# A change to a kernel

A Trainium2 kernel in raw Bass. Each change is traced through the code before it is run; then its result is given, and at the end why.

## The inputs

From the reference program:

~~~python
D_MODEL = 2048
BATCH = 1
SEQ = 256
DEPTH = 1
SSM_WIDTH = D_MODEL // 2
SSM_GROUP = 16
SSM_GROUPS = SSM_WIDTH // SSM_GROUP
SSM_STATE = 64
ATTN_WIDTH = D_MODEL - SSM_WIDTH
HEAD_DIM = 128
N_HEADS = ATTN_WIDTH // HEAD_DIM
DILATED_BRANCHES = ((128, 1), (512, 4), (2048, 16))
FFN_HIDDEN = ((8 * D_MODEL + 3 * 256 - 1) // (3 * 256)) * 256
IN_PROJ_WIDTH = SSM_WIDTH + 3 * ATTN_WIDTH
N_MOD = 6
DT_MIN = 1e-3
DT_MAX = 1e-1
NORM_EPS = 1e-6
MASK_VALUE = -1e30
DEPTH_2 = 2
GRID_W = 64
CTX_LEN = 256
ROPE_THETA = 10000.0
Q_BLOCK = 128
LN_EPS = 1e-6
RMS_EPS = 1e-6
A_HEADS = 8
A_Q_LORA = 768
A_KV_LORA = 512
A_NOPE = 128
A_ROPE = 64
A_V = 128
A_SCALE = (A_NOPE + A_ROPE) ** -0.5
B_HEADS = 8
B_KV_HEADS = 2
B_GROUP = B_HEADS // B_KV_HEADS
B_HEAD_DIM = 128
B_SCALE = B_HEAD_DIM ** -0.5
A_WIDTH = A_HEADS * A_V
B_WIDTH = B_HEADS * B_HEAD_DIM
ATTN_WIDTH_2 = A_WIDTH + B_WIDTH
C_EXPAND = 2
C_WIDTH = C_EXPAND * D_MODEL
C_GROUPS = 16
N_EVEN = (DEPTH_2 + 1) // 2
def setup_inputs(seed=0):
    out = dict(first_inputs(seed))
    for name, value in second_inputs(seed + 1).items():
        if name != "x":
            out[name + "_2"] = value
    return out
def setup_inputs(seed=0):
    import zlib
    import numpy as np
    out = dict(_drawn_inputs(seed))
    spreads = {}
    factors = {'norm1_w': 8.0,
     'ssm_a_re': 64.0,
     'ssm_a_im': 64.0,
     'ssm_log_dt': 64.0,
     'ssm_b_re': 64.0,
     'ssm_b_im': 64.0,
     'ssm_c_re': 64.0,
     'ssm_c_im': 64.0,
     'q_norm_w': 8.0,
     'k_norm_w': 8.0,
     'norm2_w': 8.0,
     'ctx_2': 8.0,
     'c_ctx_2': 5.682,
     'ada_b_2': 8.0,
     'ln_b_2': 4.135,
     'w_in_attn_2': 3.416,
     'wq_b_2': 8.0,
     'q_lora_norm_2': 8.0,
     'kv_lora_norm_2': 8.0,
     'wkv_b_2': 5.081,
     'q_norm_b_2': 24.734,
     'k_norm_b_2': 26.119,
     'w_out_attn_2': 3.517}
    for name, (base, spread) in spreads.items():
        noise = np.random.default_rng([zlib.crc32(name.encode()), seed]).standard_normal(out[name].shape)
        drawn = base * np.exp(spread * noise) if base else spread * noise
        out[name] = __import__('jax').numpy.asarray(drawn.astype(out[name].dtype))
    for name, factor in factors.items():
        out[name] = (out[name] * factor).astype(out[name].dtype)
    return out
~~~

## The kernel

This version passes the check below. Parts that the changes do not touch are left out, as marked.

~~~python
from contextlib import ExitStack
import numpy as np
import concourse.bass as bass
from concourse import mybir
P = 128
D = 2048
S = 256
TT = S // P
KT = D // P
CW = 512
F32 = mybir.dt.float32
F32R = mybir.dt.float32r
# ... lines 13 to 39 left out
COLS = {}
_o = 0
for _n, _w in (("c", 16), ("c2", 16), ("cctx", 16), ("n1", 16), ("n2", 16), ("bada", 96), ("bada2", 96), ("qn", 1),
               ("kn", 1), ("ssmd", 8), ("ql", 6), ("kvl", 4), ("are", 32), ("aim", 32), ("ldt", 32), ("slope", 8)):
    COLS[_n] = slice(_o, _o + _w)
    _o += _w
NCOLS = _o
def at(n, per=0, i=None):
    return n if i is None else i * per + n
class Chain:
    def __init__(self, eng, sem):
        self.eng, self.sem, self.n, self.i, self.lo, self.per, self.n0 = eng, sem, 0, None, 0, 0, 0
# ... lines 52 to 54 left out
    def wait(self):
        if self.i is None:
# ... lines 57 to 60 left out
        self.i, self.lo, self.per, self.n0 = i, lo, per, self.n
# ... lines 62 to 65 left out
def program(nc, dram, out):
    ctx = ExitStack()
    sem_names = {}
    def sem(name):
        if name not in sem_names:
            sem_names[name] = ctx.enter_context(nc.semaphore(name))
        return sem_names[name]
# ... lines 73 to 80 left out
    araw = sb(ctx, "araw", [P, 4, 2, CW])
    condz = sb(ctx, "cond_windows", [P, 2, KT, 35])
    sel = sb(ctx, "select", [P, 2, 8])
    powers = sb(ctx, "powers", [P, 2, CW])
# ... lines 85 to 92 left out
    ones = sb(ctx, "ones", [P, P])
    cols = sb(ctx, "cols", [P, NCOLS])
    cond = sb(ctx, "cond", [P, 48])
    modc = sb(ctx, "modc", [P, 192])
    modx = sb(ctx, "modx", [P, 32])
# ... lines 98 to 104 left out
    psum = ctx.enter_context(nc.psum_tensor("psum", [P, 8, CW], F32))
# ... lines 106 to 123 left out
    s_acc, s_red, s_mod = sem("ada_ops"), sem("ada_reduced"), sem("mod_ready")
    s_slot = [sem(f"ada_slot_landed{j}") for j in range(8)]
    s_zc, s_aused, s_condz, s_sel = sem("cond_windows_zero"), sem("ada_round_used"), sem("cond_windows_ready"), sem("select_ready")
# ... lines 127 to 131 left out
    def load(sp, u, src, w=CW, per=0, i=None):
        kn = src.shape[1]
        if i is not None or u >= RING:
            sp.wait_ge(s_lo, at(u - RING + 1, per, i))
        sp.dma_start(raw[:, u % RING, 0:kn, 0:w], src).then_inc(s_raw[u % RING], 16)
    def high(act, u, w=CW, kn=2, per=0, i=None):
        act.wait_ge(s_raw[u % RING], 16 * (u // RING + 1) + (16 if u >= U_AIN + UPC else 0))
        if i is not None or u >= SPLITS:
            act.wait_ge(s_mm, at(u - SPLITS + 1, per, i))
        nc.scalar.copy(whi[:, u % SPLITS, 0:kn, 0:w], raw[:, u % RING, 0:kn, 0:w]).then_inc(s_hi, 1)
    def low(dve, u, w=CW, kn=2, per=0, i=None):
        dve.wait_ge(s_hi, at(u + 1, per, i))
        if i is not None or u >= SPLITS:
# ... lines 145 to 147 left out
    def multiply(pe, u, tiles, kt, last_kt, w=CW, kn=2, per=0, i=None, first_kt=0):
# ... lines 149 to 158 left out
    def multiply_turned(pe, u, kt, bank):
        pe.wait_ge(s_lo, u + 1)
        for k in range(2):
            for f in range(4):
                o = psum[:, bank + f // 2, f % 2 * S:(f % 2 + 1) * S]
                h, lw = (w[:, u % SPLITS, k, f * P:(f + 1) * P] for w in (whi, wlo))
                nc.tensor.matmul(o, h, hh[:, kt + k], start=(kt + k == 0 and f % 2 == 0), stop=False)
                nc.tensor.matmul(o, lw, hh[:, kt + k], start=False, stop=False)
                ins = nc.tensor.matmul(o, h, hl[:, kt + k], start=False, stop=(kt + k == KT - 1 and f % 2 == 1))
# ... lines 168 to 196 stand in the diff
            n = r // 8
            st = next(k for k, (p0, np_, v) in enumerate(PE_SETS) if p0 <= n < p0 + np_)
            p0, np_, vectors = PE_SETS[st]
            if r == 8 * p0:
                if st == 0:
                    pe.wait_ge(s_condz, 4)
                elif SET_BANKS[st][0] == SET_BANKS[st - 1][1]:
                    pe.wait_ge(s_mcol, st)
                else:
# ... lines 206 to 212 stand in the diff
                    kt, g = (2 * r + e) % 16, 2 * half + e
                    ins = nc.tensor.matmul(psum[32 * g:32 * g + 32, SET_BANKS[st][0]],
                                           condz[:, vectors - 1, kt, 3 - pi:35 - pi],
                                           slot(2 * r + e)[0][:, half * CW:(half + 1) * CW], start=(pi == 0 and kt < 2),
                                           stop=(pi == np_ - 1 and kt >= 14), tile_position=(0, 32 * g))
            ins.then_inc(s_aused, 1)
    def set_rounds(st):
        return 8 * (PE_SETS[st][0] + PE_SETS[st][1])
    def set_row_act(act, st):
        act.wait_ge(s_aused, set_rounds(st))
# ... lines 223 to 225 left out
    def set_turn_pe(pe, st):
# ... lines 227 to 230 left out
        np_, vectors = PE_SETS[st][1:]
# ... lines 232 to 235 left out
                ins = nc.tensor.matmul(o[:, 4 * half + j], arow[:, j * P:(j + 1) * P], sel[:, half, 0:n],
                                       start=True, stop=True)
        ins.then_inc(s_atr, 1)
    def set_store_dve(dve, st):
        p0, np_, vectors = PE_SETS[st]
        c0, n = 8 * PE_PAIRS[p0], 8 * np_
# ... lines 242 to 251 stand in the diff
        elif q < 36:
# ... lines 253 to 298 stand in the diff
        for t in range(TT):
            for c in range(4):
                ch(nc.vector.bn_stats(stat[:, t, c], src[:, t, c * CW:(c + 1) * CW]))
        norm_rest_dve(dve, ch, k, src, xn, rms)
    def norm_rest_dve(dve, ch, k, src, xn, rms, beside=None):
# ... lines 304 to 318 left out
        for cs in (slice(0, CW), slice(CW, D)):
            for t in range(TT):
                if rms:
                    ins = nc.vector.tensor_scalar(xn[:, t, cs], src[:, t, cs], rstd[:, t], None, ALU.mult)
                else:
                    ins = nc.vector.tensor_scalar(xn[:, t, cs], src[:, t, cs], mv[:, t, 0:1], rstd[:, t],
# ... lines 325 to 363 left out
    def gate_dve(dve, k, col0, diag, r0=0, r1=4):
        for r in range(r0, r1):
# ... lines 366 to 368 left out
            for j in range(4):
                c = col0 + 4 * r + j
                ins = nc.vector.tensor_scalar(diag[:, r % 2, j * P:(j + 1) * P], ident[:], modc[:, c:c + 1], None,
                                              ALU.mult)
            ins.then_inc(s_diag, 1)
    def gate_pe(pe, k, diag, bank=6, r0=0, r1=4):
        for r in range(r0, r1):
# ... lines 376 to 379 left out
            nc.tensor.matmul(psum[:, bank], ones[:], diag[:, r % 2], start=True, stop=True).then_inc(s_grow, 1)
# ... lines 381 to 385 left out
    arawf = araw[:].rearrange("p a b c -> p (a b c)")
# ... lines 387 to 394 left out
    powf = powers[:].rearrange("p a b -> p (a b)")
# ... lines 396 to 401 left out
    ct = [v.rearrange("p (r g d c) -> p r g d c", r=2, g=16, d=4) for v in (xf, arawf)]
# ... lines 403 to 409 left out
    count = xf[:, 512:1024].rearrange("p (t s) -> p t s", t=TT)
# ... lines 411 to 427 left out
    s_mh, s_ones = sem("minus_half"), sem("ones")
# ... lines 429 to 434 left out
    def ssm_params_dve(dve, ch):
# ... lines 436 to 439 left out
        are, aim = cols[:, COLS["are"]], cols[:, COLS["aim"]]
# ... lines 441 to 536 left out
    def ssm_params_act(act):
        act.wait_ge(s_const, 16)
        nc.scalar.activation(small[0], cols[:, COLS["ldt"]], ACT.Exp).then_inc(s_fun, 1)
# ... lines 540 to 589 left out
    def skip_act(act):
        for i in range(4):
            for pp in range(4):
                ins = nc.scalar.copy(d4[32 * i:32 * i + 32, pp::4], cols[32 * pp:32 * pp + 32, COLS["ssmd"]])
# ... lines 594 to 608 left out
    def u4_part(copy, b, pp):
        for i in range(4):
            src = psum[32 * pp:32 * pp + 32, 4:6].rearrange("p b (f m i) -> p b f m i", f=2, i=4)[:, :, :, :, i]
            ins = copy(u4(b)[32 * i:32 * i + 32, :, pp::4], src)
# ... lines 613 to 740 left out
    def a1_turn_pe(pe, h, i=None):
# ... lines 742 to 744 left out
        if i is not None or h >= 1:
# ... lines 746 to 750 left out
    def a1_qkT_act(act, h, i=None):
        act.wait_ge(s_qc, 1)
        act.wait_ge(s_qkt, at(h + 1, 1, i))
        if i is not None or h >= 1:
            act.wait_ge(s_sc, at(h, 1, i))
        nc.scalar.activation(qkT[:, 0], psum[:, 2, 0:S], ACT.Copy, scale=qcol[:, 0:1])
        nc.scalar.activation(qkT[:, 1], psum[:, 2, S:2 * S], ACT.Copy, scale=cols[:, COLS["kn"]]).then_inc(s_qkT, 1)
    def a1_scores_pe(pe, h, i=None):
        pe.wait_ge(s_qkT, at(h + 1, 1, i))
        if i is not None or h >= 1:
# ... lines 761 to 765 left out
    def a1_max_dve(dve, ch, h, i=None):
        dve.wait_ge(s_sc, at(h + 1, 1, i))
        if i is not None or h >= 1:
            dve.wait_ge(s_pt, at(h, 1, i))
        sl = cols[:, bass.ds(at(COLS["slope"].start + h, 1, i), 1)]
# ... lines 771 to 776 left out
    def a1_exp_act(act, h, i=None):
        act.wait_ge(s_mx, at(h + 1, 1, i))
        for t in range(TT):
            ins = nc.scalar.activation(prob[:, t], prob[:, t], ACT.Exp, bias=neg[:, t:t + 1])
        ins.then_inc(s_ex, 1)
    def a1_prob_dve(dve, ch, h, i=None):
        dve.wait_ge(s_ex, at(h + 1, 1, i))
        ch(nc.vector.tensor_tensor(prob, prob, count, ALU.mult))
# ... lines 785 to 788 left out
    def a1_pturn_pe(pe, h, i=None):
# ... lines 790 to 792 left out
        if i is not None or h >= 1:
            pe.wait_ge(s_pT, at(h, 1, i))
        for kt in range(2):
# ... lines 796 to 799 left out
    def a1_pT_act(act, h, i=None):
        act.wait_ge(s_pt, at(h + 1, 1, i))
        if i is not None or h >= 1:
            act.wait_ge(s_pv, at(h, 1, i))
        nc.scalar.copy(probT, psum[:, 0].rearrange("p (k s) -> p k s", k=2)).then_inc(s_pT, 1)
    def a1_pv_pe(pe, h, i=None):
        pe.wait_ge(s_pT, at(h + 1, 1, i))
        if i is not None or h >= 1:
# ... lines 808 to 868 left out
    def glu_dve(dve):
        for n in range(5):
            if n < 4:
                dve.wait_ge(s_gt, n + 1)
                v = yT[:, 2 * n:2 * n + 2]
                nc.vector.tensor_tensor(v, v, psum[:, 4 + n % 2].rearrange("p (a b) -> p a b", a=2),
                                        ALU.mult).then_inc(s_gy, 1)
            if n >= 1:
# ... lines 877 to 883 stand in the diff
                load(sp, u0 + j, w_rows(w, 2 * order[j % UPC], 2)[:, :, bass.ds(at(c0 + (j // UPC) * CW, 2 * CW, i), CW)],
                     per=2 * UPC, i=i)
        if peel:
            step(None)
        for i in range(int(peel), steps):
            step(i)
    def pairs_act(act, u0, steps, evac, beside=None):
        def step(i, first=False, beside=None):
            for j in range(2 * UPC):
                if evac and j % UPC == 3 and not (first and j == 3):
# ... lines 894 to 897 left out
        step(None, True)
        if beside:
            step(1)
            step(2, beside=beside)
        for i in range(3 if beside else 1, steps):
            step(i)
        if evac:
            evac(act, 2 * steps - 1, 0, None)
    def pairs_dve(dve, u0, steps, evac=None, ch=None, ch_per=0, before_last=None):
        def step(i, first=False):
            for j in range(2 * UPC):
                if evac and j % UPC == 3 and not (first and j == 3):
                    evac(dve, j // UPC - 1, 2, i)
                if first and u0 == U_OUT and j < 7:
                    continue
                g = 7 if u0 == U_OUT else 6
                if i is None and j in (g, g + 1):
                    gate_dve(dve, 0 if u0 == U_OUT else 2, 32 if u0 == U_OUT else 128, diag, j - g + 2, j - g + 3)
                low(dve, u0 + j, per=2 * UPC, i=i)
        step(None, True)
        for i in range(1, steps):
            step(i)
# ... lines 920 to 923 left out
    def pairs_pe(pe, u0, steps, s_ev, b0=0, beside=None):
        def step(i, first=False, beside=None):
            for j in range(2 * UPC):
                c = j // UPC
                if j % UPC == 0 and not first:
# ... lines 929 to 932 left out
        step(None, True)
        if beside:
            step(1)
            step(2, beside=beside)
        for i in range(3 if beside else 1, steps):
            step(i)
# ... lines 939 to 946 left out
    def in_load(sp, n):
        c = IN_ORDER[n // UPC]
        load(sp, U_IN + n, w_rows(dram["w_in"][0], 2 * (n % UPC), 2)[:, :, c * CW:(c + 1) * CW])
# ... lines 950 to 956 left out
    def glu_load(sp, n):
        c, j = n // 4, n % 4
        load(sp, U_GLU + n, w_rows(dram["ssm_w_glu"][0], 2 * j, 2)[:, :, c * CW:(c + 1) * CW])
    def in_sp(sp):
        for n in range(8 * UPC):
# ... lines 962 to 965 left out
            if n == 48:
                sp.wait_ge(s_y, 1)
                sp.dma_start(dist, dram["dist"].rearrange("(t p) s -> p t s", p=P)).then_inc(s_dist, 16)
                sp.dma_start(count, dram["count"].rearrange("(t p) s -> p t s", p=P)).then_inc(s_dist, 16)
# ... lines 970 to 972 left out
        slots_sp(sp, 64, 72)
        for n in range(3, 8):
            glu_load(sp, n)
        slots_sp(sp, 72, 104)
# ... lines 977 to 1152 left out
    def in_dve(dve, ch):
        for n in range(44):
            if n < 8:
                turn_dve(dve, 0, h32, mscale, modc[:, 0:16], n, n + 1)
# ... lines 1157 to 1227 left out
    def out_sp(sp):
        for n in range(4 * UPC):
            load(sp, U_OUT + n, w_rows(dram["w_out"][0], 2 * (n % UPC), 2)[:, :, (n // UPC) * CW:(n // UPC + 1) * CW])
            if n == 3:
                sp.wait_ge(s_pr, 8)
                sp.dma_start(x[:], dram["x"][0].rearrange("(t p) n -> p t n", p=P)).then_inc(s_x, 16)
            if n < 28:
                slots_sp(sp, 104 + 2 * n, 106 + 2 * n)
    def out_pe(pe):
        for n in range(4 * UPC):
# ... lines 1238 to 1245 left out
            if n in (4, 5, 7, 8):
                r = (4, 5, 7, 8).index(n)
# ... lines 1248 to 1255 left out
    def out_act(act):
        for n in range(7, 4 * UPC):
            if n in (7, 8, 10, 11):
                r = (7, 8, 10, 11).index(n)
# ... lines 1260 to 1264 left out
    def gated(dve, ch, c, per, i, u0, dst, src, scale, s_ev, row, mixed_tmp, b0=0):
# ... lines 1266 to 1273 left out
        nc.vector.scalar_tensor_tensor(out=dst[:, :, cs], in0=src[:, :, cs], scalar=scale, in1=mixed_tmp,
                                       op0=ALU.mult, op1=ALU.add).then_inc(s_ev, 1)
        dve.wait_ge(s_ev, at(c + 1, per, i))
        for t in range(TT):
            ch(nc.vector.bn_stats(stat[:, t, at(c, per, i)], dst[:, t, cs]))
# ... lines 1279 to 1285 left out
    ffn_slots = sb(f2, "ffn_slots", [P, 4, 2 * CW])
# ... lines 1287 to 1291 left out
    lng = sb(f, "lng", [P, D])
# ... lines 1293 to 1295 left out
    ADA24 = (0, 2, 5, 7, 9, 11, 13, 15)
    BANK = (0, 4, 0, 4)
    class Hidden:
        def __init__(self, name, u0, wg, wu, wd, gcol, ucol, steps, fourier):
            self.u0, self.wg, self.wu, self.wd, self.gcol, self.ucol = u0, wg, wu, wd, gcol, ucol
            self.steps, self.fourier = steps, fourier
# ... lines 1302 to 1308 left out
        def used(self, c, j):
            return (self.u0 + j + 1) if isinstance(c, int) and c == 0 else c * 24 + (self.u0 - 8 + j + 1)
    def hidden_sp(sp, H, c, q=None, perq=0, lo=0):
        n = 24 if not isinstance(c, int) or c > 0 else 16
        before = (c - 1) * CW if isinstance(c, int) else sp.snap((c - 1) * CW)
        for j in range(n):
            if j < 16:
                w, col = ((H.wg, H.gcol), (H.wu, H.ucol))[j // 8]
                src = w_rows(w, 2 * (j % 8), 2)[:, :, bass.ds(before + (CW + col), CW)]
            else:
                jj = j - 16
                rows = H.wd.rearrange("(k p) n -> k p n", p=P)[bass.ds(4 * (c - 1) + 2 * (jj % 2), 2)]
                src = rows.rearrange("k p n -> p k n")[:, :, (jj // 2) * CW:(jj // 2 + 1) * CW]
            load(sp, src=src, **H.unit(c, j))
            if not H.fourier and c == 0 and j == 15:
                sp.wait_ge(s_oev, 4)
# ... lines 1325 to 1338 stand in the diff
        sp.dma_start(dft[:, :, 0:129], table[:, :, 0:129]).then_inc(s_dft, 16)
        sp.dma_start(dft[:, :, 129:256], table[:, :, 257:384]).then_inc(s_dft, 16)
        sp.dma_start(dft2[:], dram["dft2"].rearrange("(t p) n -> p t n", p=P)).then_inc(s_dft, 16)
        sp.dma_start(lng[:], dram["ln_g_2"][1].partition_broadcast(P)).then_inc(s_rows, 16)
        sp.dma_start(lnb[:], dram["ln_b_2"][1].partition_broadcast(P)).then_inc(s_rows, 16)
    def hidden_end_sp(sp, H):
        c = H.steps
        for jj in range(8):
            src = w_rows(H.wd, 4 * (c - 1) + 2 * (jj % 2), 2)[:, :, (jj // 2) * CW:(jj // 2 + 1) * CW]
            load(sp, H.u0 + 24 * c - 8 + jj, src)
    def hidden_high_act(act, H, c, r):
        act.wait_ge(H.a, c)
        if r == 0:
            act.wait_ge(s_mm, H.used(c, -1))
        nc.scalar.copy(hidh[:, 2 * r:2 * r + 2], hid4[:, 2 * r:2 * r + 2]).then_inc(H.h, 1)
    def hidden_low_dve(dve, H, c, r):
        dve.wait_ge(H.h, c * 2 + (r - 1))
        if r == 0:
            dve.wait_ge(s_mm, H.used(c, -1))
        nc.vector.tensor_tensor(hidl[:, 2 * r:2 * r + 2], hid4[:, 2 * r:2 * r + 2],
                                hidh[:, 2 * r:2 * r + 2].bitcast(F32), ALU.subtract).then_inc(H.l, 1)
    def hidden_silu_act(act, H, c):
        act.wait_ge(s_mm, H.used(c, 7))
# ... lines 1362 to 1376 left out
    def hidden_act(act, H, c):
        first = isinstance(c, int) and c == 0
        if first:
            turn_act(act, 4 if H.fourier else 1, h32, hh, 0, 4)
            high(act, **H.unit(c, 4))
        for j in range(4 if first else 0, 16 if first else 24):
            if not first:
                for r in range(2):
                    if j == PARTS_AT[H.fourier][r]:
# ... lines 1386 to 1388 left out
            if not H.fourier and c == 9:
                if j == 2:
                    set_row_act(act, 3)
                if j in (14, 16, 20, 22):
                    r = (14, 16, 20, 22).index(j)
                    gate_act(act, 1, row2, 7, r, r + 1)
            if not H.fourier and c == 10 and j in range(6, 21, 2):
                turn_act(act, 2, h32, ch_h, j // 2 - 3, j // 2 - 2)
            if H.fourier and c == 6 and j in (14, 16, 20, 22):
                r = (14, 16, 20, 22).index(j)
                gate_act(act, 3, row2, 7, r, r + 1)
            if H.fourier and j == 23:
                hidden_store_act(act, H, c)
            if not first or j > 4:
                high(act, **H.unit(c, j))
            if first and 5 <= j < 9:
                turn_act(act, 4 if H.fourier else 1, h32, hh, j - 1, j)
        if H.fourier and first:
            hidden_store_act(act, H, c)
    def hidden_end_act(act, H):
# ... lines 1409 to 1411 left out
        for jj in range(8):
            high(act, H.u0 + 24 * c - 8 + jj)
    def hidden_up_dve(dve, H, c):
        dve.wait_ge(s_mm, H.used(c, 15))
        later = not isinstance(c, int) or c >= 1
        if H.fourier:
# ... lines 1418 to 1444 left out
    def hidden_add_dve(dve, H, c, n):
        dve.wait_ge(s_mm, H.used(c, 17 + 2 * n))
        o = xacc[:, :, n * CW:(n + 1) * CW]
        nc.vector.tensor_tensor(o, o, psum[:, BANK[n]:BANK[n] + 2], ALU.add).then_inc(H.dv, 1)
    def first_turn_dve(dve, H, r0, r1):
        if H.fourier:
            turn_dve(dve, 4, h32, mscale, modc[:, 144:160], r0, r1)
        else:
            turn_dve(dve, 1, h32, mscale, modc[:, 48:64], r0, r1)
    def hidden_dve(dve, H, c, q=None, perq=0, lo=0):
        first, second = (isinstance(c, int) and c == v for v in (0, 1))
        n = 16 if first else 24
        if first:
            first_turn_dve(dve, H, 0, 3)
            if H.fourier:
                low(dve, H.u0 + 3)
            first_turn_dve(dve, H, 3, 4)
        for j in range(4 if first else 0, n):
            if not first:
                for r in range(2):
                    if j == PARTS_AT[H.fourier][r]:
                        hidden_low_dve(dve, H, c, r)
                if second and j == 3 and not H.fourier:
                    hidden_up_dve(dve, H, 0)
                if not second and j in (1, 3):
                    hidden_add_dve(dve, H, c - 1, 2 + j // 2)
                if H.fourier and j == 7:
                    hidden_product_dve(dve, H, c - 1)
                if j == 19:
                    hidden_up_dve(dve, H, c)
# ... lines 1475 to 1480 stand in the diff
                        gate_dve(dve, 1, 80, diag, 2 + (j - 15) // 2, 3 + (j - 15) // 2)
                    if j in (18, 19):
                        ctx_stats_dve(dve, chd[0], j - 18)
                    if j == 21:
                        ctx_norm_dve(dve, chd[0])
                if H.fourier and c == 6:
# ... lines 1487 to 1490 left out
                if not H.fourier and c == 10 and j in range(4, 19, 2):
                    turn_dve(dve, 2, h32, mscalex, modx[:, 0:16], j // 2 - 2, j // 2 - 1, (7, 7))
                if second and j == 21:
                    dve.wait_ge(s_zero, 3 if H.fourier else 1)
                if j in (21, 23):
                    hidden_add_dve(dve, H, c, (j - 21) // 2)
# ... lines 1497 to 1506 stand in the diff
            ada_store(dve, q)
    def hidden_end_dve(dve, ch, H):
        c = H.steps
        for n in (2, 3):
            hidden_add_dve(dve, H, c - 1, n)
# ... lines 1512 to 1514 left out
        for jj in range(8):
            low(dve, H.u0 + 24 * c - 8 + jj)
            if jj in (5, 7):
                hidden_tail_dve(dve, ch, H, (jj - 5) // 2)
# ... lines 1519 to 1535 left out
    def last_norm_dve(dve, ch):
# ... lines 1537 to 1541 left out
        for t in range(TT):
            ch(nc.vector.scalar_tensor_tensor(out=x[:, t], in0=x[:, t], scalar=mv[:, t, 0:1], in1=lng[:],
# ... lines 1544 to 1576 left out
    def hidden_down_pe(pe, H, c, jj, unit):
        n = jj // 2
        if jj < 2:
            pe.wait_ge(H.l, c * 2 - 1 + jj)
        if jj == 0:
# ... lines 1582 to 1585 left out
        if jj == 2 and (not isinstance(c, int) or c >= 2):
            pe.wait_ge(H.dv, c * 4 - 4)
        if jj in (4, 6):
            pe.wait_ge(H.dv, c * 4 + (n - 5))
        multiply(pe, tiles=[(hidh, hidl, t, BANK[n] + t) for t in range(TT)], kt=2 * (jj % 2), last_kt=3, **unit)
    def hidden_pe(pe, H, c, q=None, perq=0, lo=0):
        first = isinstance(c, int) and c == 0
        later = not isinstance(c, int) or c >= 2
        k, kn = (4, 5) if H.fourier else (1, 1)
        if first:
            turn_pe(pe, k, xn, kn, 0, 4)
        for j in range(16 if first else 24):
            if first and j < 8:
                pe.wait_ge(s_hl, 8 * k + j + 1)
            if j == 0 and not first:
# ... lines 1601 to 1603 left out
            if j == 8 and not first:
                pe.wait_ge(H.a, c * 1)
            if j < 16:
                multiply_turned(pe, H.unit(c, j)["u"], 2 * (j % 8), 2 * (j // 8))
                if first and j < 4:
                    turn_pe(pe, k, xn, kn, j + 4, j + 5)
            else:
                hidden_down_pe(pe, H, c, j - 16, H.unit(c, j))
            if not first:
                if H.fourier and j == 3:
# ... lines 1614 to 1625 stand in the diff
            if H.fourier and c == 6 and j in (11, 13, 17, 19):
                r = (11, 13, 17, 19).index(j)
# ... lines 1628 to 1634 stand in the diff
    def hidden_end_pe(pe, H):
        c = H.steps
        if H.fourier:
            hidden_dft2_pe(pe, H, c - 1)
        for jj in range(8):
            hidden_down_pe(pe, H, c, jj, {"u": H.u0 + 24 * c - 8 + jj})
    ffn = Hidden("ffn", U_FFN, dram["w_ffn_gate"][0], dram["w_ffn_up"][0], dram["w_ffn_down"][0], 0, 0, FFN_CH, False)
    fou = Hidden("fourier", U_FOU, dram["w_in_fourier_2"][0], dram["w_in_fourier_2"][0], dram["w_out_fourier_2"][0],
                 4096, 0, FCH, True)
    def ffn_steps(eng, step):
        for c, q in enumerate((None, 20, 22, 32, 34, 36, 38, 40, 42, None, None)):
            step(c, q, 0, 0)
    def fourier_steps(eng, step):
# ... lines 1648 to 1653 stand in the diff
    kvb = sb(g2, "kvb", [P, 4, 512])
    qb = sb(g2, "qb", [P, TT, 1024])
    g1 = ExitStack()
    ch_h = sb(g1, "ctxh", [P, KT, S], F32R)
    ch_l = sb(g1, "ctxl", [P, KT, S], F32R)
    g1.close()
# ... lines 1660 to 1678 left out
    kbT = powers
# ... lines 1680 to 1683 left out
    prob2 = arawf[:, 0:1024].rearrange("p (t s) -> p t s", t=TT)
    pT2 = arawf[:, 1024:2048].rearrange("p (k s) -> p k s", k=4)
    junk2 = arawf[:, 0:1024]
    rtmp = arawf[:, 2048:3072]
    diag2 = rtmp.rearrange("p (r n) -> p r n", r=2)
    kpe = arawf[:, 3584:3712].rearrange("p (t n) -> p t n", t=TT)
    rope_a = arawf[:, 3712:3968].rearrange("p (t n) -> p t n", t=TT)
# ... lines 1691 to 1709 left out
    def ctx_norm_dve(dve, ch):
        ch(nc.vector.tensor_scalar(mscalex[:], modx[:, 16:32], 1.0, None, ALU.add))
# ... lines 1712 to 1717 left out
    def ctx_load(sp, k):
        c, w = CTX[k // UPC]
        load(sp, U_CTX + k, w_rows(dram["w_in_attn_2"][0], 2 * (k % UPC), 2)[:, :, c:c + w], w)
# ... lines 1721 to 1773 left out
    def ctx_dve(dve, ch):
# ... lines 1775 to 1779 left out
        for k in range(-8, 3 * UPC):
# ... lines 1781 to 1784 left out
            if k == 4:
                ch(nc.vector.tensor_scalar(mscale[:], modc[:, 112:128], 1.0, None, ALU.add))
                norm_rest_dve(dve, ch, 3, x, xn, False)
            if 11 <= k < 19:
                turn_dve(dve, 3, h32, mscale, modc[:, 96:112], k - 11, k - 10)
            low(dve, U_CTX + k, CTX[k // UPC][1] if k >= 0 else CW)
    AIN = ((0, 512, 0), (512, 320, 2), (768, 512, 4), (2368, 512, 0), (1344, 512, 2), (1856, 512, 4))
    def ain_sp(sp):
        w = dram["w_in_attn_2"][0]
# ... lines 1794 to 1820 left out
    def ain_act(act):
        for a in range(6 * UPC):
            if a == 3:
                ctx_evac(act, 2)
            elif a % UPC == 3:
# ... lines 1826 to 1828 left out
            if a in (28, 29, 30, 36, 37, 38, 39):
                z_turn_act(act, (28, 29, 30, 36, 37, 38, 39).index(a))
# ... lines 1831 to 1894 left out
    def rope(ch, v, heads, n, table, tmp, done=None):
# ... lines 1896 to 1905 left out
        ins = V.tensor_tensor(v, v, t, ALU.add)
        ch(ins)
        ch.wait()
        if done is not None:
            V.tensor_copy(st6[:, 0, 0:1], st6[:, 0, 1:2]).then_inc(done, 1)
    def ain_dve(dve, ch):
        for a in range(6 * UPC):
# ... lines 1913 to 1916 left out
            if a in (29, 31, 32, 37, 38, 39, 40):
                z_turn_dve(dve, (29, 31, 32, 37, 38, 39, 40).index(a))
# ... lines 1919 to 1926 left out
    def ain_pe(pe):
        pe.wait_ge(s_hl, 32)
        for a in range(6 * UPC):
# ... lines 1930 to 1933 left out
            if a in (24, 25, 26, 32, 33, 34, 35):
                z_turn_pe(pe, (24, 25, 26, 32, 33, 34, 35).index(a))
# ... lines 1936 to 1939 left out
    def z_turn_pe(pe, r):
# ... lines 1941 to 1947 left out
        for j in range(4):
            if r < 3:
                src = cq[:, j % 2, (2 * r + j // 2) * P:(2 * r + j // 2 + 1) * P]
            else:
                src = ckv[:, j, (r - 3) * P:(r - 2) * P]
            ins = nc.tensor.transpose(psum[:, 6 + r % 2, j * P:(j + 1) * P], src, ident[:])
        ins.then_inc(s_zt, 1)
    def z_turn_act(act, r):
        act.wait_ge(s_zt, r + 1)
        if r < 3:
            for j in range(2):
                c = COLS["ql"].start + 2 * r + j
                ins = nc.scalar.activation(cqTh[:, 2 * r + j], psum[:, 6 + r % 2, j * S:(j + 1) * S], ACT.Copy,
                                           scale=cols[:, c:c + 1])
        else:
            c = COLS["kvl"].start + r - 3
            ins = nc.scalar.activation(ckvTh[:, r - 3], psum[:, 6 + r % 2], ACT.Copy, scale=cols[:, c:c + 1])
        ins.then_inc(s_zh, 1)
    def z_turn_dve(dve, r):
        dve.wait_ge(s_zh, r + 1)
        for j in range(2 if r < 3 else 1):
            if r < 3:
                c, i0, o, h = (COLS["ql"].start + 2 * r + j, psum[:, 6 + r % 2, j * S:(j + 1) * S],
                               cqTl[:, 2 * r + j], cqTh[:, 2 * r + j])
            else:
                c, i0, o, h = COLS["kvl"].start + r - 3, psum[:, 6 + r % 2], ckvTl[:, r - 3], ckvTh[:, r - 3]
            ins = nc.vector.scalar_tensor_tensor(out=o, in0=i0, scalar=cols[:, c:c + 1], in1=h.bitcast(F32),
# ... lines 1975 to 2000 left out
    def pair_load(sp, i, s):
        kn, w = pair_unit(s)
        if s < 6:
            src = w_rows(dram["wq_b_2"][0], s, 1)[:, :, 384 * i:384 * i + 384]
        elif s in (8, 9):
            src = w_rows(dram["wkv_b_2"][0], 2 * (s - 8), 2)[:, :, 512 * i:512 * i + 512]
        else:
            c = 2880 + CW * GATE_COLS[i]
            src = w_rows(dram["w_in_attn_2"][0], 2 * gate_unit(s), 2)[:, :, c:c + CW]
        load(sp, U_PAIR + 16 * i + s, src, w)
# ... lines 2011 to 2018 left out
    def pair_mult(pe, i, s):
# ... lines 2020 to 2028 left out
        elif s in (8, 9):
# ... lines 2030 to 2088 left out
        for kt in range(4):
# ... lines 2090 to 2097 left out
        for kt in range(4):
# ... lines 2099 to 2102 left out
    def pairs_pe2(pe):
        for s in range(6):
            pair_mult(pe, 0, s)
            if s in (0, 1, 3):
                k_turn_pe(pe, (0, 1, 3).index(s))
# ... lines 2108 to 2143 left out
        ins = nc.scalar.copy(qT2[:, 0], psum[:, 0, 0:S])
# ... lines 2145 to 2329 left out
    def mid_norm_dve(dve, ch):
# ... lines 2331 to 2346 left out
        nc.vector.tensor_copy(neg[:, 0:1], cols[:, 0:1]).then_inc(s_xn, 2)
# ... lines 2348 to 2359 left out
    def rest_sp(sp):
        ctx_sp(sp)
        sp.wait_ge(s_tp, 24)
        sp.dma_start(rope_a[:], dram["rope_a"].rearrange("(t p) n -> p t n", p=P)).then_inc(s_ropes, 16)
        sp.dma_start(rope_b[:], dram["rope_b"].rearrange("(t p) n -> p t n", p=P)).then_inc(s_ropes, 16)
        sp.dma_start(wqk[:, 0], dram["q_norm_b_2"][0].partition_broadcast(P)).then_inc(s_ropes, 16)
        sp.dma_start(wqk[:, 1], dram["k_norm_b_2"][0].partition_broadcast(P)).then_inc(s_ropes, 16)
# ... lines 2367 to 2372 left out
        sp.dma_start(gain3, dram["ln_g_2"][0].partition_broadcast(P)).then_inc(s_rows, 16)
        sp.dma_start(bias3[:], dram["ln_b_2"][0].partition_broadcast(P)).then_inc(s_rows, 16)
# ... lines 2375 to 2430 left out
    def _(sp):
        sp.dma_start(cols[:], dram["cols"]).then_inc(s_const, 16)
        sp.dma_start(ident[:], dram["ident"]).then_inc(s_one, 16)
        sp.dma_start(pre[:, 1024:3072].rearrange("p (r n) -> p r n", r=2), dram["b_pad"].rearrange("r p n -> p r n")).then_inc(s_b, 16)
        slots_sp(sp, 0, 4)
        sp.dma_start(x[:], dram["x"][0].rearrange("(t p) n -> p t n", p=P)).then_inc(s_x, 16)
        sp.dma_start(pre[:, 4096:6144].rearrange("p (r n) -> p r n", r=2), dram["c_pad"].rearrange("r p n -> p r n")).then_inc(s_cpad, 16)
# ... lines 2438 to 2444 left out
    def _(pool):
# ... lines 2446 to 2449 left out
        nc.gpsimd.memset(ones[:], 1.0).then_inc(s_ones, 1)
# ... lines 2451 to 2464 left out
    def _(act):
        act.wait_ge(s_const, 16)
        nc.scalar.activation(cond[:], cols[:, 0:48], ACT.Silu).then_inc(s_sil, 1)
        act.wait_ge(s_zc, 1)
        for v, c in enumerate(("c", "c2")):
            nc.scalar.activation(condz[:, v, :, 3], cols[:, COLS[c]], ACT.Silu).then_inc(s_condz, 1)
        nc.scalar.activation(condz[:, 1, :, 7], cols[:, COLS["cctx"]], ACT.Silu).then_inc(s_condz, 2)
# ... lines 2472 to 2488 left out
    def _(dve):
# ... lines 2490 to 2501 left out
        nc.vector.tensor_scalar(qcol[:], cols[:, COLS["qn"]], HD ** -0.5, None, ALU.mult).then_inc(s_qc, 1)
# ... lines 2503 to 2524 left out
    def _(pe):
# ... lines 2526 to 2573 left out
def kernel(**inputs):
# ... lines 2575 to 2606 left out
    dram = {k: nc.dram_tensor("in_" + k, v.shape, F32, kind="ExternalInput").ap() for k, v in arrays.items()}
# ... lines 2608 to 2611 left out
~~~

## The check

Each version is built for the chip and then run in the instruction-level simulator with its race detector on. The run must end, and the outputs must be finite and agree with the reference within bounds. A version can fail by a data race, a semaphore race, a deadlock, NaN or inf, wrong values, a read of memory that it has not written, or a refusal by the build. The simulator fills memory that was never written with NaN and refuses most reads of bytes that still belong to an earlier tile.

## Change 1, to the kernel above

~~~diff
--- before.py
+++ after.py
@@ -168,29 +168,40 @@
         ins.then_inc(s_mm, 1)
     def lat(b0):
         return [(hh, hl, t, b0 + t) for t in range(TT)]
-    PE_PAIRS = (0, 1, 2, 3, 4, 5, 6, 7, 8, 9, 12, 13, 14, 15)
-    PE_SETS = ((0, 4, 1), (4, 2, 1), (6, 4, 1), (10, 4, 2))
+    PE_PAIRS = (0, 1, 2, 3, 4, 5, 6, 7, 8, 9, 12, 13, 14)
+    PE_SETS = ((0, 4, 1), (4, 2, 1), (6, 4, 1), (10, 3, 2))
     SET_BANKS = ((6, 7), (6, 7), (6, 7), (7, 7))
-    PHASES = ((0, 8), (64, 8), (160, 4))
-    ADA_ROUNDS = 8 * len(PE_PAIRS)
+    R_FFN = 80
+    SLOT_USES = (8, 20)
     def slot(m):
-        ph = (m >= 64) + (m >= 160)
-        k, n = m - PHASES[ph][0], PHASES[ph][1]
-        b = k % n
-        if ph == 0:
-            t = start_slots[:, b]
-        elif ph == 1:
+        if m < 64:
+            return start_slots[:, m % 8], s_slot[m % 8], 16 * (m // 8 + 1)
+        if m < 160:
+            k = m - 64
+            b = k % 8
             t = arawf[:, 1024 * b:1024 * b + 1024] if b < 4 else kt4f[:, 1024 * (b - 4):1024 * (b - 3)]
-        else:
-            t = ffn_slots[:, b]
-        return t, s_slot[b], 16 * ((0, 8, 20)[ph] + k // n + 1), (m - n) // 2 + 1 if k >= n else 0
+            return t, s_slot[b], 16 * (SLOT_USES[0] + k // 8 + 1)
+        return ffn_slot(*divmod(m - 160, 6))
+    def ffn_slot(step, k):
+        s = 8 * step + k
+        return ffn_slots[:, s % 4], s_slot[4 + s % 4], 16 * (SLOT_USES[1] + s // 4 + 1)
     def slots_sp(sp, m0, m1):
         for m in range(m0, m1):
             pair, kt = PE_PAIRS[m // 16], m % 16
             w, c = (dram["w_ada"][0], pair) if pair < 12 else (dram["ada_w_2"][0], pair - 12)
-            t, landed, _, used = slot(m)
-            if used:
-                sp.wait_ge(s_aused, used)
+            t, landed, _ = slot(m)
+            if 8 <= m < 64 or 72 <= m < 160:
+                sp.wait_ge(s_aused, (m - 8) // 2 + 1)
+            elif m >= 160:
+                step, k = divmod(m - 160, 6)
+                if k < 2:
+                    if step:
+                        sp.wait_ge(s_aused, R_FFN + 3 * step)
+                elif k < 4:
+                    if step:
+                        sp.wait_ge(s_dual, 2 * step - 3 + k - 1)
+                else:
+                    sp.wait_ge(s_aused, R_FFN + 3 * step + 1)
             sp.dma_start(t, w[kt * P:(kt + 1) * P, c * 1024:(c + 1) * 1024]).then_inc(landed, 16)
     def rounds_pe(pe, r0, r1):
         for r in range(r0, r1):
@@ -206,7 +217,7 @@
                     pe.wait_ge(s_arow, st)
             pi = n - p0
             for e in range(2):
-                _, landed, count, _ = slot(2 * r + e)
+                _, landed, count = slot(2 * r + e)
                 pe.wait_ge(landed, count)
             for half in range(2):
                 for e in range(2):
@@ -242,10 +253,10 @@
         bias = cols[:, COLS["bada"].start + c0:COLS["bada"].start + c0 + n]
         dve.wait_ge(s_atr, st + 1)
         if vectors == 2:
-            nc.vector.tensor_tensor(modx[:], psum[:, 7, n:2 * n], bias, ALU.add)
+            nc.vector.tensor_tensor(modx[:, 0:n], psum[:, 7, 32:32 + n], bias, ALU.add)
         nc.vector.tensor_tensor(modc[:, c0:c0 + n], psum[:, 7, 0:n], bias, ALU.add).then_inc(s_mcol, 1)
-    def dve_rank(q):
-        return q - 20 if q < 24 else q - 28
+    def pair_rank(q):
+        return (q - 20) // 2 if q < 24 else (q - 28) // 2
     def ada_src(q):
         if q < 24:
             w, c = dram["w_ada"][0], q
@@ -253,46 +264,73 @@
             w, c = dram["ada_w_2"][0], q - 24
         else:
             w, c = dram["ada_w_2"][1], q - 36
-        return w.rearrange("(k p) n -> p k n", p=P), c * CW
-    def ada_load(sp, q, jj):
-        src, c = ada_src(q)
-        g = dve_rank(q)
-        for n in (2 * jj, 2 * jj + 1):
-            if g == 0 and n < 4:
-                sp.wait_ge(s_aused, set_rounds(2))
-            else:
-                sp.wait_ge(s_acc, 16 * g + 2 * (n - 3))
-            sp.dma_start(araw[:, n % 4], src[:, 2 * n:2 * n + 2, c:c + CW]).then_inc(s_slot[4 + n % 4], 16)
-    acc = powers
-    def ada_sum(dve, q, jj):
-        g = dve_rank(q)
-        if jj == 0 and g >= 2:
-            dve.wait_ge(s_red, g - g % 2)
-        for kt in range(4 * jj, 4 * jj + 4):
-            if kt % 2 == 0:
-                dve.wait_ge(s_slot[4 + kt // 2 % 4], 16 * (20 + 2 * g + kt // 8 + 1))
-            c0 = 0 if q < 24 else 16
-            dst, w, s = acc[:, q % 2], araw[:, kt // 2 % 4, kt % 2], cond[:, c0 + kt:c0 + kt + 1]
-            if kt == 0:
-                ins = nc.vector.tensor_scalar(dst, w, s, None, ALU.mult)
-            else:
-                dve.wait_ge(s_acc, 16 * g + kt)
-                ins = nc.vector.scalar_tensor_tensor(out=dst, in0=w, scalar=s, in1=dst, op0=ALU.mult, op1=ALU.add)
-            ins.then_inc(s_acc, 1)
+        return w, c * CW
+    def ada_load(sp, q, kt):
+        w, c = ada_src(q)
+        n = 16 * pair_rank(q) + kt
+        if n < 4:
+            sp.wait_ge(s_aused, set_rounds(2))
+        else:
+            sp.wait_ge(s_acc, n - 3)
+        sp.dma_start(arawf[:, 1024 * (kt % 4):1024 * (kt % 4) + 1024],
+                     w[kt * P:(kt + 1) * P, c:c + 2 * CW]).then_inc(s_slot[kt % 4], 16)
+    acc = powers[:].rearrange("p a b -> p (a b)")
+    def ada_sum(dve, q, kt):
+        g = pair_rank(q)
+        if kt == 0 and g:
+            dve.wait_ge(s_red, g)
+        dve.wait_ge(s_slot[kt % 4], 16 * (SLOT_USES[1] + 4 * g + kt // 4 + 1))
+        c0 = 0 if q < 24 else 16
+        w, s = arawf[:, 1024 * (kt % 4):1024 * (kt % 4) + 1024], cond[:, c0 + kt:c0 + kt + 1]
+        if kt == 0:
+            ins = nc.vector.tensor_scalar(acc, w, s, None, ALU.mult)
+        else:
+            dve.wait_ge(s_acc, 16 * g + kt)
+            ins = nc.vector.scalar_tensor_tensor(out=acc, in0=w, scalar=s, in1=acc, op0=ALU.mult, op1=ALU.add)
+        ins.then_inc(s_acc, 1)
     def ada_reduce(pe, q):
-        g = dve_rank(q)
-        pe.wait_ge(s_acc, 16 * (g + 2))
+        g = pair_rank(q)
+        pe.wait_ge(s_acc, 16 * (g + 1))
         if g:
             pe.wait_ge(s_mod, g)
-        for c in range(2):
-            for j in range(4):
-                ins = nc.tensor.matmul(psum[:, 6, 4 * c + j:4 * c + j + 1], acc[:, c, j * P:(j + 1) * P], ones[:, 0:1],
+        for j in range(8):
+            ins = nc.tensor.matmul(psum[:, 6, j:j + 1], acc[:, j * P:(j + 1) * P], ones[:, 0:1], start=True, stop=True)
+        ins.then_inc(s_red, 1)
+    def ada_store(dve, q):
+        dve.wait_ge(s_red, pair_rank(q) + 1)
+        bias = cols[:, COLS["bada"].start + 4 * q:COLS["bada"].start + 4 * q + 8]
+        nc.vector.tensor_tensor(modc[:, 4 * q:4 * q + 8], psum[:, 6, 0:8], bias, ALU.add).then_inc(s_mod, 1)
+    s_dual, s_dred = sem("two_vector_ops"), sem("two_vector_reduced")
+    def dual_load(sp, kt):
+        t, landed, _ = ffn_slot(kt // 2, 6 + kt % 2)
+        sp.wait_ge(s_aused, R_FFN + 3 * (kt // 2) + 2)
+        sp.dma_start(t, dram["ada_w_2"][0][kt * P:(kt + 1) * P, 3 * 1024:4 * 1024]).then_inc(landed, 16)
+    def dual_sum(dve, kt):
+        w, landed, count = ffn_slot(kt // 2, 6 + kt % 2)
+        dve.wait_ge(landed, count)
+        if kt:
+            dve.wait_ge(s_dual, kt)
+        for v in range(2):
+            s = cond[:, 16 + 16 * v + kt:17 + 16 * v + kt]
+            if kt == 0:
+                ins = nc.vector.tensor_scalar(acc2[:, v], w, s, None, ALU.mult)
+            else:
+                ins = nc.vector.scalar_tensor_tensor(out=acc2[:, v], in0=w, scalar=s, in1=acc2[:, v],
+                                                     op0=ALU.mult, op1=ALU.add)
+        ins.then_inc(s_dual, 1)
+    def dual_reduce(pe):
+        pe.wait_ge(s_dual, 16)
+        pe.wait_ge(s_mod, 8)
+        for v in range(2):
+            for j in range(8):
+                ins = nc.tensor.matmul(psum[:, 6, 8 * v + j:8 * v + j + 1], acc2[:, v, j * P:(j + 1) * P], ones[:, 0:1],
                                        start=True, stop=True)
-        ins.then_inc(s_red, 2)
-    def ada_store(dve, q):
-        dve.wait_ge(s_red, dve_rank(q) + 2)
-        bias = cols[:, COLS["bada"].start + 4 * q:COLS["bada"].start + 4 * q + 8]
-        nc.vector.tensor_tensor(modc[:, 4 * q:4 * q + 8], psum[:, 6, 0:8], bias, ALU.add).then_inc(s_mod, 2)
+        ins.then_inc(s_dred, 1)
+    def dual_store(dve):
+        dve.wait_ge(s_dred, 1)
+        bias = cols[:, COLS["bada"].start + 120:COLS["bada"].start + 128]
+        nc.vector.tensor_tensor(modc[:, 120:128], psum[:, 6, 0:8], bias, ALU.add)
+        nc.vector.tensor_tensor(modx[:, 24:32], psum[:, 6, 8:16], bias, ALU.add)
     s_st, s_rs, s_xn = sem("norm_stats"), sem("norm_rstd"), sem("normed")
     s_tp, s_h32, s_hh, s_hl = sem("turned"), sem("turned32"), sem("turned_high"), sem("turned_low")
     def norm_dve(dve, ch, k, src, xn, rms):
@@ -877,7 +915,6 @@
                 k = slice(2 * n - 2, 2 * n)
                 dve.wait_ge(s_gh, n)
                 nc.vector.tensor_tensor(hl[:, k], yT[:, 2 * n - 2:2 * n], hh[:, k].bitcast(F32), ALU.subtract).then_inc(s_gl, 1)
-    ADA_AFTER = (0, 2, 3, 5, 6, 8, 9, 11)
     def pairs_sp(sp, u0, w, steps, i0=0, c0=0, peel=False, order=tuple(range(8))):
         def step(i):
             for j in range(2 * UPC):
@@ -1325,14 +1362,16 @@
             if H.fourier and c == 0 and j == 15:
                 tables_sp(sp)
             if not H.fourier and c == 9 and j == 0:
-                sp.wait_ge(s_acc, 16 * 16)
+                sp.wait_ge(s_acc, 16 * 8)
                 sp.dma_start(actx, dram["ctx_2"][0].rearrange("(t p) n -> p t n", p=P)).then_inc(s_ctx, 16)
-            pos = ADA24 if n == 24 else ADA_AFTER
-            if q is not None and j in pos:
-                a = pos.index(j)
-                ada_load(sp, q + a // 4, a % 4)
-            if not H.fourier and 1 <= c <= 8 and j % 3 == 2:
-                slots_sp(sp, 160 + 8 * (c - 1) + j // 3, 160 + 8 * (c - 1) + j // 3 + 1)
+            if q is not None and j in ADA24:
+                for kt in range(2 * ADA24.index(j), 2 * ADA24.index(j) + 2):
+                    ada_load(sp, q, kt)
+            if not H.fourier and 1 <= c <= 8:
+                if j % 3 == 2 and j < 18:
+                    slots_sp(sp, 144 + 6 * (c - 1) + j // 3, 144 + 6 * (c - 1) + j // 3 + 1)
+                if j in (20, 23):
+                    dual_load(sp, 2 * (c - 1) + (j - 20) // 3)
     def tables_sp(sp):
         sp.wait_ge(s_post, 2)
         table = dram["dft"].rearrange("(t p) n -> p t n", p=P)
@@ -1475,6 +1514,7 @@
                 if not H.fourier and c == 9:
                     if j == 8:
                         set_store_dve(dve, 3)
+                        dual_store(dve)
                     if j == 10:
                         gate_dve(dve, 1, 80, diag, 0, 2)
                     if j in (15, 17):
@@ -1497,10 +1537,11 @@
             low(dve, **H.unit(c, j))
             if first and j < 8:
                 first_turn_dve(dve, H, j, j + 1)
-            pos = ADA24 if n == 24 else ADA_AFTER
-            if q is not None and j in pos:
-                a = pos.index(j)
-                ada_sum(dve, q + a // 4, a % 4)
+            if q is not None and j in ADA24:
+                for kt in range(2 * ADA24.index(j), 2 * ADA24.index(j) + 2):
+                    ada_sum(dve, q, kt)
+            if not H.fourier and not first and c <= 8 and j in (18, 20):
+                dual_sum(dve, 2 * (c - 1) + (j - 18) // 2)
         if H.fourier and first:
             hidden_up_dve(dve, H, 0)
         if q is not None:
@@ -1614,12 +1655,13 @@
                     hidden_dft2_pe(pe, H, c - 1)
                 if H.fourier and j == 19:
                     hidden_dft1_pe(pe, H, c)
-            if not H.fourier and 1 <= c <= 8 and j % 6 == 5:
-                r = 80 + 4 * (c - 1) + j // 6
+            if not H.fourier and 1 <= c <= 8 and j in (5, 11, 17):
+                r = R_FFN + 3 * (c - 1) + j // 6
                 rounds_pe(pe, r, r + 1)
             if not H.fourier and c == 9:
                 if j == 4:
                     set_turn_pe(pe, 3)
+                    dual_reduce(pe)
                 if j in (11, 13, 17, 19):
                     r = (11, 13, 17, 19).index(j)
                     gate_pe(pe, 1, diag, 7, r, r + 1)
@@ -1628,7 +1670,7 @@
                 gate_pe(pe, 3, diag, 7, r, r + 1)
             if not H.fourier and c == 10 and j in range(2, 17, 2):
                 ctx_turn_pe(pe, j // 2 - 1)
-            if q is not None and j == (13 if first else 19):
+            if q is not None and j == 19:
                 ada_reduce(pe, q)
         if H.fourier and first:
             hidden_dft1_pe(pe, H, c)
@@ -1648,6 +1690,7 @@
         for c, q in enumerate((None, None, 44, None, 46, None, None, None)):
             step(c, q, 0, 0)
     chd = []
+    acc2 = lng[:].rearrange("p (v n) -> p v n", v=2)
     condf = condz[:].rearrange("p v k n -> p (v k n)")
     g2 = ExitStack()
     ckv = sb(g2, "ckv", [P, 4, KVL])
~~~

### Trace

1. The hunks, in order.
 - PE_PAIRS drops to 13, and PE_SETS' last set becomes (10,3,2). `R_FFN` and `SLOT_USES` appear. `slot` is split, and `ffn_slot(step,k)` uses `ffn_slots[s%4]` with `s_slot[4+s%4]`.
 - `slots_sp` takes new waits on `s_aused` and `s_dual`. `rounds_pe` unpacks three values.
 - The set-3 store writes `modx[:,0:n]` from bank 7 columns 32..32+n.
 - `ada_load/sum/reduce/store` now work per pair of q, with tiles in `arawf[1024*(kt%4)]` on `s_slot[0..3]`; `acc` is flat `powers`, and `s_red` and `s_mod` step by 1.
 - New `dual_*` functions use `acc2`, `s_dual`, `s_dred` and bank 6 columns 0..15.
 - `ADA_AFTER` is removed. `hidden_sp` waits for `s_acc` 128, loads two kt per ADA24 position, calls `slots_sp(144+6*(c-1)+j//3)` and calls `dual_load`.
 - `hidden_dve` adds `dual_store` and `dual_sum`. `hidden_pe` runs three rounds per step and `dual_reduce`. `acc2` is a view of `lng`.

2. Round bookkeeping. 13 pairs of 16 tiles make m = 0..207, two per round, so rounds 0..103. Sets 0 to 2 end at `set_rounds(2)` = 8*(6+4) = 80, which is m = 159. The FFN then needs rounds 80..103. `R_FFN + 3*(c-1) + j//6` gives 80, 81, 82 at c=1 and 101, 102, 103 at c=8. The rounds are complete.

3. Do the start and middle tiles keep their counts? For m=64, k=0, b=0, the count is 16*9. For m=159, k=95, b=7, the count is 16*(8+11+1) = 320. The old expression gave the same. The reuse wait for m=72 is (72-8)//2+1 = 33, as (m-n)//2+1 was. So after m=159 every `s_slot` stands at 320.

4. FFN tile numbering. `slot` maps m >= 160 through `divmod(m - 160, 6)`, so c=1 should want m=160..165 and c=8 m=202..207. Which tiles does SP load? `slots_sp(sp, 144 + 6 * (c - 1) + j // 3, ...)` at j=2,5,...,17 gives m=144..149 at c=1, 150..155 at c=2, 156..161 at c=3 and 186..191 at c=8.

5. Are 144..159 perhaps not loaded before? `out_sp` has `if n < 28: slots_sp(sp, 104 + 2 * n, 106 + 2 * n)`, which at n=27 ends with 158 and 159; `in_sp` covers 64..104. So 144..159 are loaded a second time, and m=192..207 are never loaded. This is a fault in the tile base, off by 16.

6. What the second load of m=144 does at c=1. In `slots_sp`, 72 <= 144 < 160 takes the wait `s_aused >= (144-8)//2+1 = 69`. Its target is k=80, b=0: `arawf[:, 0:1024]`, incrementing `s_slot[0]`. In the same step q=20, so `ada_load(sp, 20, 0)` at j=0 waits for `s_aused >= 80` and sends kt=0 to `arawf[:, 0:1024]`, also incrementing `s_slot[0]`. Then j=2 issues kt=2 and 3 and, right after, m=144.

7. Does anything order m=144 after kt=0's DMA, or after the DVE read of it? `s_aused` 69 was already passed when 80 was. The ring loads at j=1 and j=2 wait for `s_lo` at u-RING+1, an older unit. No printed wait at that point names `s_slot[0]` or an `s_acc` value covering kt=0; kt=1, 2 and 3 have n < 4 and take the same `s_aused` 80 branch. Both DMAs come from SP, but the Trainium skill states that two DMAs through the same queue are not ordered in their writes, and that the completion semaphore is the ordering. So two DMAs write the same 4 KiB per partition with nothing between them, and the DVE's kt=0 `tensor_scalar` reads those bytes unordered with the second write.

8. The same happens at j=5, 8 and 11: m=145..147 write `arawf` blocks 1..3, where kt=1..3 and their successors live. The `s_slot[0]` wait in `ada_sum`, 16*(20+0+0+1) = 336, can be met by a mix of kt=0's and m=144's increments, so a semaphore race rides on the same pair of DMAs.

9. PE side. Round 80 at c=1, j=5 waits for slot(160): s=0, `s_slot[4]` at 16*21 = 336. The only load giving that increment at c=1 before `dual_load` is m=148 (b=4), issued at j=14 into `kt4f`, not `ffn_slots[0]`. slot(161) needs `s_slot[5]` at 336, which m=149 gives at j=17. RING and SPLITS are in lines left out, so whether SP can get that far ahead of PE, or the engines stall, is not decidable. If PE passes, it reads an `ffn_slots` block that this path has not loaded. Either outcome comes after the DMA at j=2.

10. Remaining places. `dual_load` at k=6,7 uses s=8*step+6 and +7, blocks 2 and 3, after tiles k=2,3; it waits for `R_FFN+3*step+2`, the end of round 2 of the step, which read k=2,3. That is consistent in design, and a k=4 load waits for round 0 of the step. For k=2,3 of the next step the `s_dual` wait is 2*step-3+k-1: step=1, k=2 gives 0, and k=3 gives 1, but dual kt=0 (block 2) is counted 1 after its sum, so k=2 waits for nothing. By itself this would be another unordered overwrite of block 2, at c=2 in the intended numbering. With the 144 base, step 1 is reached later.

11. `acc2` as [P,2,1024] over `lng` [P,2048] fits, and `lng` is loaded later by `tables_sp` in the Fourier part. Bank 6 columns 0..15 in `dual_reduce` follow `s_mod` 8. For `modx[:,0:16]`, vectors=2 gives n=24, so `modx[:,0:24]` is read from columns 32..55; the row-turn lines are left out. Other waits on `s_mod` are not visible.

12. Weighing. The duplicated tiles of step 6 write into live `arawf` blocks at c=1, j=2, before PE's round 80 can stall or read unloaded slots, and before the `s_dual` slip of step 10 matters. The overlap has no ordering on any schedule. The mixed semaphore count is close behind, and a stall or unwritten read comes later. The forecast is a data race on `arawf[:, 0:1024]`.

Verdict before the run: it fails with a data race (chance of passing: 2 in 100).

### Result

The version failed with a data race.

~~~text
RaceCondition: Single-core race (core 0)
WRITE(araw) without proper synchronization with prior op WRITE(araw) that updates ada_slot_landed0 to 336, but this WRITE only waited on ada_slot_landed0 >= 320. Both are SDMA packets (numbered per (queue, engine) ring, over the whole run, in the order their producers registered them): prior is packets on HWDGE queue of SP (qSPDynamicHW) engines 0,1,2,3,4,5,6,7,8,9,10,11,12,13,14,15 (#289 on engine 0); current is packets on HWDGE queue of SP (qSPDynamicHW) engines 0,1,2,3,4,5,6,7,8,9,10,11,12,13,14,15 (#295 on engine 0): same ring (engine 0), but no packet from #289 up to (not including) #295  [cut]
Prior Instruction I-607 :  SP DMACopy wait:S[ada_round_used]>=80 out=[dt.float32@araw_set:[[4096, 128], [1, 1024]]] in=[dt.float32@in_w_ada_set+10240:[[12288, 128], [1, 1024]]] queue=qSPDynamicHW mode=Copy oob_is_err=True cce_op=AluOpType.bypass single_packet=False ant_dge_precooked=True  update:S[ada_slot_landed0]+=16
Current Instruction I-619 :  SP DMACopy wait:S[ada_round_used]>=69 out=[dt.float32@araw_set:[[4096, 128], [1, 1024]]] in=[dt.float32@in_w_ada_set+9216:[[12288, 128], [1, 1024]]] queue=qSPDynamicHW mode=Copy oob_is_err=True cce_op=AluOpType.bypass single_packet=False ant_dge_precooked=True  update:S[ada_slot_landed0]+=16
~~~

## Trying a fix

Steps 5 to 7 hold: I-607 is kt=0, which waits for 80; I-619 is m=144, which waits for 69. Both raise `ada_slot_landed0`, 320 to 336 first. Base 160 is needed. Step 10's `s_dual` wait is one short for both k=2 and k=3.

~~~diff
--- before.py
+++ after.py
@@ -200,5 +200,5 @@
                 elif k < 4:
                     if step:
-                        sp.wait_ge(s_dual, 2 * step - 3 + k - 1)
+                        sp.wait_ge(s_dual, 2 * step - 3 + k)
                 else:
                     sp.wait_ge(s_aused, R_FFN + 3 * step + 1)
@@ -1370,5 +1370,5 @@
             if not H.fourier and 1 <= c <= 8:
                 if j % 3 == 2 and j < 18:
-                    slots_sp(sp, 144 + 6 * (c - 1) + j // 3, 144 + 6 * (c - 1) + j // 3 + 1)
+                    slots_sp(sp, 160 + 6 * (c - 1) + j // 3, 160 + 6 * (c - 1) + j // 3 + 1)
                 if j in (20, 23):
                     dual_load(sp, 2 * (c - 1) + (j - 20) // 3)
~~~

Tiles 160..207 now fill `ffn_slots` and leave `arawf` to `ada_load`. Waits of 2*step-1 and 2*step cover the sums of kt=2*step-2 and 2*step-1 before blocks 2 and 3 are overwritten. These sums come one step earlier, so the waits should close no cycle. The life of `lng` as `acc2`, the left-out turn of set 3 and the unsignalled `dual_store` remain risks, but the counts agree, so a pass is likely. Chance of passing: 85 in 100.

The patched version passed the check.

The pass confirms the base of 160 as the cure, though the patched version was not run on a chip. No run tested the `s_dual` hunk alone. "One short" is right as a count, but the code already orders both overwrites: at c=2, j=7 SP waits for `s_acc` 19, raised after both sums of c=1, and later steps do likewise. That hunk repeats existing order; nothing of the change is given up.

## Why change 1 failed

The deciding rule is in the Trainium skill's DMA page: two DMAs through one queue are not ordered in their writes. Where both write the same bytes, a wait on the first one's completion semaphore, or on work that has itself waited for it, before the second is issued gives the order. Before the change, the loads of the FFN steps began at tile 160 and went to `ffn_slots`, separate from `araw`. A chip would be harmed: the vector sum could read pair 9's weights in place of q=20's.

The trace in hindsight. The forecast was right, by the real cause. Steps 4 to 8 decided it.

Step 5: "64..104" ends one too far; `slots_sp(sp, 72, 104)` stops at 103, and `out_sp` begins with 104.

Step 10: "another unordered overwrite of block 2" is false. The `s_dual` wait value is 0, but at c=2, j=7 SP's `ada_load(sp, 22, 6)` waits for `s_acc` 19, before the k=2 tile goes out at j=8. The DVE reaches 19 only in step c=2, after `dual_sum(dve, 1)` at c=1 has itself waited for `s_dual` 1, which is kt=0's sum. The clause of step 12 on "the `s_dual` slip" falls with it, for the slip never matters here. In "the end of round 2", 82 ends round 81, number 1 if the first is 0.

Step 11: "Other waits on `s_mod` are not visible" overlooks `pe.wait_ge(s_mod, g)` in `ada_reduce`.

Step 9's stall rests on the left-out RING and SPLITS; no run shows it.

To carry over. When a change renumbers a tile stream, check that each caller's first and last index meets the previous caller's end and the branch bounds of the slot map, so that no tile is skipped, and none is loaded twice, least of all into a buffer now used by another stream.
